# A change to a kernel

A Trainium2 kernel in raw Bass. Each change is traced through the code before it is run; then its result is given, and at the end why.

## The inputs

From the reference program:

~~~python
D_MODEL = 2048
BATCH = 1
SEQ = 512
DEPTH = 1
D_MIX = D_MODEL
NSA_HEADS = 8
NSA_KV_HEADS = 2
NSA_GROUP = NSA_HEADS // NSA_KV_HEADS
NSA_HEAD_DIM = 128
NSA_WIDTH = NSA_HEADS * NSA_HEAD_DIM
NSA_KV_WIDTH = NSA_KV_HEADS * NSA_HEAD_DIM
CMP_BLOCK = 32
CMP_STRIDE = 16
SLC_BLOCK = 64
SLC_TOP_N = 16
WINDOW = 512
SLC_QBLK = 64
WIN_QBLK = 128
RWKV_WIDTH = D_MIX - NSA_WIDTH
RWKV_HEAD_DIM = 64
RWKV_HEADS = RWKV_WIDTH // RWKV_HEAD_DIM
DECAY_LORA = 64
AAA_LORA = 64
SHIFT_COLS = 3 * RWKV_WIDTH + DECAY_LORA + AAA_LORA
NUM_BUCKETS = 32
MAX_DISTANCE = 1024
NORM_EPS = 1e-6
RWKV_GN_EPS = 64e-5
COL_Q = NSA_WIDTH
COL_KV = 6 * NSA_KV_WIDTH
COL_GATE = 3 * NSA_HEADS
COL_ZA = NSA_WIDTH
COL_ZB = RWKV_WIDTH
IN_COLS = COL_Q + COL_KV + COL_GATE + COL_ZA + SHIFT_COLS + COL_ZB
DEPTH_2 = 2
CHUNK = 64
Q_BLOCK = 128
N_MIXERS = 2
EPS = 1e-6
A_HEADS = 16
A_NOPE = 128
A_ROPE = 64
A_QK = A_NOPE + A_ROPE
A_V = 128
A_Q_LORA = 512
A_KV_LORA = 512
A_WIDTH = A_HEADS * A_V
def setup_inputs(seed=0):
    out = dict(first_inputs(seed))
    for name, value in second_inputs(seed + 1).items():
        if name != "x":
            out[name + "_2"] = value
    return out
def setup_inputs(seed=0):
    import zlib
    import numpy as np
    out = dict(_drawn_inputs(seed))
    spreads = {}
    factors = {'cmp_pos_k': 8.0,
     'rwkv_ln_b': 3.672,
     'a_norm_2': 8.0,
     'a_q_norm_2': 8.0,
     'a_kv_norm_2': 8.0,
     'a_q_gain_2': 8.0,
     'a_k_gain_2': 8.0,
     'b_norm_2': 4.89,
     'b_q_gain_2': 8.0,
     'b_k_gain_2': 8.0,
     'b_lambda_q2_2': 36.07,
     'b_lambda_k2_2': 9.693,
     'b_subln_2': 178.058,
     'b_lambda_q1_2': 2.824,
     'b_lambda_k1_2': 5.071}
    for name, (base, spread) in spreads.items():
        noise = np.random.default_rng([zlib.crc32(name.encode()), seed]).standard_normal(out[name].shape)
        drawn = base * np.exp(spread * noise) if base else spread * noise
        out[name] = __import__('jax').numpy.asarray(drawn.astype(out[name].dtype))
    for name, factor in factors.items():
        out[name] = (out[name] * factor).astype(out[name].dtype)
    return out
~~~

## The kernel

This version passes the check below. Parts that the changes do not touch are left out, as marked.

~~~python
from contextlib import ExitStack, contextmanager
import numpy as np
import concourse.bass as bass
from concourse import mybir
F32 = mybir.dt.float32
F32R = mybir.dt.float32r
I32 = mybir.dt.int32
ALU = mybir.AluOpType
ACT = mybir.ActivationFunctionType
AX = mybir.AxisListType.X
P = 128
T = 512
TB = T // P
# ... lines 14 to 18 left out
NH, NKV, HD = 8, 2, 128
# ... lines 20 to 27 left out
NBUCKET, MAXDIST = 32, 1024
# ... lines 29 to 33 left out
AH, AV = 16, 128
# ... lines 35 to 49 left out
    at, out = 0, {}
# ... lines 51 to 54 left out
def constants():
# ... lines 56 to 59 left out
        at, w = cols[name]
# ... lines 61 to 90 left out
    half = NBUCKET // 2
    large = half + (np.log(nf / np.float32(half)) / np.float32(np.log(MAXDIST / half)) * np.float32(half)).astype(np.int32)
    b = np.where(nd < half, nd, np.minimum(large, NBUCKET - 1))
# ... lines 94 to 103 left out
        at = base
# ... lines 105 to 124 left out
class Kernel:
    def __init__(self, nc, ctx, dram):
# ... lines 127 to 129 left out
        at = [aligned(nc)]
# ... lines 131 to 134 left out
        self.XL = self.sb("XL", [P, KT, T], F32R)
        self.RESR = nc.alloc_sbuf_tensor_at("RESR", [P, KT, T], F32R, offset=at[0])
        self.XHF = nc.alloc_sbuf_tensor_at("XHF", [P, KT, T], F32, offset=at[1])
        self.XLF = nc.alloc_sbuf_tensor_at("XLF", [P, KT, T], F32, offset=at[2])
        self.XHT, self.XLT = ([x[:, c, :] for c in range(KT)] for x in (self.XH, self.XL))
# ... lines 140 to 142 left out
        self.CR = nc.alloc_sbuf_tensor_at("CR", [P, 3, T], F32R, offset=at[3] + 4 * cc["bones"][0])
        self.PRM = self.sb("PRM", [P, 2 * P])
        at.append(aligned(nc))
        self.STG = self.sb("STG", [P, 2, T])
        self.STGR = nc.alloc_sbuf_tensor_at("STGR", [P, 2, T], F32R, offset=at[4])
        at = aligned(nc)
# ... lines 149 to 154 stand in the diff
        self.ONESR = self.sb("ONESR", [P, P], F32R)
        self.PSB = [ctx.enter_context(nc.psum_tensor(f"PS{i}", [P, T], F32)) for i in range(8)]
        self.PROJ = nc.dram_tensor("proj_scratch", [NPROJ, P, T], F32).ap()
        self.RESD = nc.dram_tensor("residual_scratch", [KT, P, T], F32).ap()
# ... lines 159 to 202 left out
        at, n = self.cc[name]
# ... lines 204 to 207 left out
        at, out = 0, []
# ... lines 209 to 215 left out
def f32(ap):
    return ap.bitcast(F32)
# ... lines 218 to 224 left out
        at = 0
# ... lines 226 to 243 left out
def start(k, st, res_out):
# ... lines 245 to 269 left out
    with k.block() as block:
# ... lines 271 to 342 left out
        def _(act):
            A = nc.scalar.activation
            def to_high(c):
                act.wait_ge(turned, c + 1)
                A(k.XH[:, c, :], TURN[c % 4][:, :], ACT.Copy, scale=k.prm("pre_g", c)).then_inc(high, 1)
            def copy(c):
                act.wait_ge(low, c + 1)
                A(k.RES[:, c, :], TURN[c % 4][:, :], ACT.Copy).then_inc(a_copied, 1)
# ... lines 351 to 370 left out
        def _(dve):
# ... lines 372 to 377 left out
            def to_low(c):
                dve.wait_ge(high, c + 1)
                V.scalar_tensor_tensor(out=k.XL[:, c, :], in0=TURN[c % 4][:, :], scalar=k.prm("pre_g", c), in1=f32(k.XH[:, c, :]), op0=ALU.mult, op1=ALU.subtract).then_inc(low, 1)
# ... lines 381 to 398 left out
class Stream:
# ... lines 400 to 427 left out
        at = 0
# ... lines 429 to 431 left out
    def split_high(self, act, n):
# ... lines 433 to 437 left out
        self.nc.scalar.activation(self.shaped(self.high, n), self.shaped(self.raw, n), ACT.Copy).then_inc(self.s_high, 1)
    def split_low(self, dve, n):
# ... lines 440 to 442 left out
        self.nc.vector.tensor_tensor(self.shaped(self.low, n), self.shaped(self.raw, n), f32(self.shaped(self.high, n)), ALU.subtract).then_inc(self.s_low, 1)
# ... lines 444 to 447 left out
        mm = self.nc.tensor.matmul
# ... lines 449 to 459 left out
        mm = self.nc.tensor.matmul
# ... lines 461 to 474 left out
        mm = self.nc.tensor.matmul
# ... lines 476 to 485 left out
        mm = self.nc.tensor.matmul
# ... lines 487 to 513 left out
    for half in (0, 8):
# ... lines 515 to 517 left out
        for half in (0, 8):
# ... lines 519 to 522 left out
        self.at = [0, 0, at]
# ... lines 524 to 539 left out
def nsa(k, st, tiles, ntile, res_out):
# ... lines 541 to 544 left out
    PTS = room.tiles(2 * TB)
    PT = [PTS[:, br * TB:(br + 1) * TB, :] for br in range(2)]
    W1 = PTS.rearrange("p a t -> p (a t)").rearrange("p (l e) -> p l e", e=P)
    VTF = room.take(4 * TB * HD)
    VT = VTF.rearrange("p (r g b d) -> p r g b d", r=2, g=NKV, b=TB)
    FB = VTF[:, 0:T + P]
# ... lines 551 to 558 left out
        at = l // STRIDE
# ... lines 560 to 572 left out
    NI, HG = 3 * TB, NH // NKV
# ... lines 574 to 587 left out
    ev_out = [k.sem(f"nsa_stored{j}") for j in range(2)]
# ... lines 589 to 606 left out
    with k.block() as block:
        @block.sync
        def _(sp):
# ... lines 610 to 617 left out
            def bias_row():
                sp.wait_ge(fb_c, 2)
                sp.dma_start(k.FBIAS, FB[0:NH, :]).then_inc(fb_out, 16)
# ... lines 621 to 625 left out
            def store(t):
                sp.wait_ge(evac_d, t + 1)
                j = features.index(t) % 2
                sp.dma_start(k.PROJ[tiles[t][1], :, :], EV[:, j, :]).then_inc(ev_out[j], 16)
# ... lines 630 to 651 left out
            def pair_inputs():
                sp.wait_ge(s_b, NI * 5)
                pair, low_rank, wa = first_pair_inputs(k)
                for c in (R0, K0, V0, WA0):
                    m = features.index(where[c])
                    sp.wait_ge(ev_out[m % 2], 16 * (m // 2) + 16)
# ... lines 658 to 672 left out
            for j in range(2):
                sp.wait_ge(ev_out[j], 16 * len(features[j::2]))
# ... lines 675 to 684 left out
        def _(pe):
# ... lines 686 to 754 left out
            def values(v):
                h, br = divmod(v, 3)
                O, g = B[4 + h % 2], h // HG
# ... lines 758 to 792 left out
        def _(act):
# ... lines 794 to 810 left out
            def copy(n):
# ... lines 812 to 815 left out
                if br == 2:
                    w = wid(n)
                    A(PTC[0:w, tb * P:(tb + 1) * P], B[2 + n % 2][0:w, 0:P], ACT.Copy).then_inc(s_pt, 1)
                else:
                    A(PT[br][:, 0:tb + 1, tb * P:(tb + 1) * P], B[2 + n % 2][:, 0:(tb + 1) * P].rearrange("p (b t) -> p b t", t=P), ACT.Copy).then_inc(s_pt, 1)
            def high(h):
# ... lines 822 to 824 left out
                A(r32(HL[:, 0, :]), TM, ACT.Copy).then_inc(s_xh, 1)
            act.wait_ge(z0, 4)
            for n, name in enumerate(("pos_k", "pos_v")):
                A(phases(KV[n][:, 2, :])[:, 0:CMP // STRIDE, :], by_phase(k.PRM[:, PC[name]:PC[name] + CMP]), ACT.Copy).then_inc(pos_c, 1)
# ... lines 829 to 854 left out
        def _(dve):
            V = nc.vector
            TTn, STT, TS = V.tensor_tensor, V.scalar_tensor_tensor, V.tensor_scalar
            def evac(t):
# ... lines 859 to 878 left out
                elif kind == "feature":
                    m = features.index(t)
                    if m >= 2:
                        dve.wait_ge(ev_out[m % 2], 16 * (m // 2))
# ... lines 883 to 903 left out
            def bias_rows():
                dve.wait_ge(fb_mm, 2)
                V.tensor_copy(FB[0:NH, 0:T], B[0][0:NH, :]).then_inc(fb_c, 1)
                V.tensor_copy(FB[0:NH, T:T + P], B[1][0:NH, 0:P]).then_inc(fb_c, 1)
# ... lines 908 to 927 left out
            def turned_values(n):
# ... lines 929 to 932 left out
                else:
                    V.tensor_copy(VT[:, n // 2, n % 2, :, :], src).then_inc(v_c, 1)
# ... lines 935 to 967 left out
            def low(h):
                dve.wait_ge(s_xh, h + 1)
                TTn(r32(HL[:, 1, :]), TM, HL[:, 0, :], ALU.subtract).then_inc(s_xl, 1)
# ... lines 971 to 1004 left out
class Marks:
    def __init__(self, k, tag, **order):
        self.order = {e: {n: j + 1 for j, n in enumerate(names)} for e, names in order.items()}
        self.sem = {e: k.sem(f"{tag}_{e}") for e in order}
        self.n = {e: len(names) for e, names in order.items()}
        self.next = dict.fromkeys(order, 0)
    def wait(self, eng, i, *steps):
        for s in steps if i >= 0 else ():
            e, name = s.split(".")
            eng.wait_ge(self.sem[e], i * self.n[e] + self.order[e][name])
    def did(self, instruction, e, name):
        assert self.order[e][name] == self.next[e] % self.n[e] + 1, (e, name, self.next[e] % self.n[e])
        self.next[e] += 1
        instruction.then_inc(self.sem[e], 1)
def rwkv(k, st, tiles, first, OU):
# ... lines 1020 to 1052 left out
    NL = len(LEVELS)
# ... lines 1054 to 1056 left out
    heads, halves, levels = range(2), range(2), range(1, NL)
    A_, B_, K_, V_ = 1, 2, 3, 4
# ... lines 1059 to 1100 left out
    def blk(b):
        return slice(b * P, (b + 1) * P)
# ... lines 1103 to 1114 left out
    with k.block() as block:
# ... lines 1116 to 1643 left out
        def _(dve):
# ... lines 1645 to 1648 left out
            TTn(M[:, 0, :], WA[:, 0:T], WA[:, 1:T + 1], ALU.subtract).then_inc(w_m, 1)
# ... lines 1650 to 1912 left out
class Angles:
# ... lines 1914 to 1944 left out
    def turns(self, dve, shift):
        V, ANG, KF, KI = self.k.nc.vector, self.ANG, self.KF, self.KI
        TWO_PI = float(2 * np.pi)
        c1 = 6.28125
        c2 = float(np.float32(np.floor((TWO_PI - c1) * 2 ** 21) / 2 ** 21))
        c3 = float(TWO_PI - c1 - c2)
# ... lines 1951 to 1954 left out
        for c in (c1, c2, c3):
# ... lines 1956 to 1958 left out
    def wrap(self, dve, out):
        V, ANG, KF = self.k.nc.vector, self.ANG, self.KF
        TWO_PI = float(2 * np.pi)
# ... lines 1962 to 1975 left out
def mixed_out(k, st, OU, angles, YL):
    nc = k.nc
    Y = k.AR[:, 8 * T:24 * T].rearrange("p (c t) -> p c t", t=T)
    SQ, ACC = k.STG, k.AR[:, 30 * T:31 * T]
# ... lines 1980 to 1989 left out
    with k.block() as block:
# ... lines 1991 to 2021 left out
        def _(act):
            nc.scalar.activation(k.XH[:, KT - 1, :], YL, ACT.Copy).then_inc(m_hi, 1)
# ... lines 2024 to 2052 left out
        def _(dve):
            nc.vector.memset(EPSC, EPS).then_inc(m_eps, 1)
            dve.wait_ge(m_hi, 1)
            nc.vector.tensor_tensor(k.XL[:, KT - 1, :], YL, f32(k.XH[:, KT - 1, :]), ALU.subtract).then_inc(m_lo, 1)
# ... lines 2057 to 2083 left out
def latent_units(st, w, wq, wkv, w_out):
# ... lines 2085 to 2091 left out
    NP = AH // 2
# ... lines 2093 to 2106 left out
    for i in range(1, NP):
# ... lines 2108 to 2112 left out
    VU[NP - 1] = kv_unit(NP - 1, P)
# ... lines 2114 to 2116 left out
def latent(k, st, units, res_out):
    nc, d = k.nc, k.d
    B, C = k.PSB, k.c
    heads, steps, halves = range(2), range(TB), range(2)
    NP = AH // 2
# ... lines 2122 to 2130 left out
    KNH, KNL, QNH = ([k.EXTR[:, 2 * n + j, :] for j in halves] for n in range(3))
    QRH = k.EXTR[:, 6, :]
    QNL = [k.ARR[:, j, :] for j in halves]
    QRL, KRH, KRL = (k.ARR[:, n, :] for n in (2, 3, 4))
    take(5 * T)
    KF, KRF, QRF, SGT = tiles(2), take(T), take(T), tiles(2)
    take(T)
    SQ, SWS = tiles(3), take(T)
    XA, XB = (x[:, 0:8, :] for x in (k.XHF, k.XLF))
    S_ = XA[:, 0:4, :].rearrange("p (j e) t -> p j e t", j=2)
    Z = [XA[:, 4:6, :], XA[:, 6:8, :]]
# ... lines 2142 to 2147 stand in the diff
    DM, COS, SIN = k.angles()
    RAW = k.AR[:, 8 * T:16 * T].rearrange("p (a t) -> p a t", t=T)
    GT, SG, RN = k.STG, (SGT[:, 0, :], SGT[:, 1, :]), SWS
    Y = k.AR[:, 8 * T:24 * T].rearrange("p (c t) -> p c t", t=T)
    FIRST = [B[2], B[3], B[5], B[6]]
    CH_, CL = ([k.RESR[:, 8 * x + c, :] for c in range(8)] for x in halves)
    XO = {1: (k.XHT[8:], k.XLT[8:]), 0: (CH_, CL)}
    RT = [COS, SIN] + [DM[:, b, :] for b in range(TB)]
    SQO, ACC = k.STG, KPR
    NHI = [k.XHT[c] for c in range(8)] + [k.XLT[c] for c in range(8)]
    NLO = [k.ARR[:, c, :] for c in range(KT)]
    SB, TBK, OB, FB, MB = B[0:2], B[2:4], B[4], B[5:7], B[7]
    OBK = (MB, FB[0], FB[1])
    TURNED, COLS = (MB, SB[0]), KPR[:, 0:TB * KT]
    AU, KU, QRU, QNU, VU, OU = units
    AT = 25
    UT = KU[1]
    N = Marks(k, "mlap",
              pe=["k0", "k1", "kt0", "kt1", "rk0", "rk1", "qr", "qn0", "qn1", "qns"],
              act=["sk0", "sk1", "rootk", "kh0", "kh1", "krh", "sqr", "sq0", "sq1", "rootq"],
# ... lines 2168 to 2176 stand in the diff
        st.by[QNU[i]] = lambda eng, i=i: N.wait(eng, i, "pe.qn1")
        st.by[VU[i]] = lambda eng, i=i: V_.wait(eng, i, "pe.b")
    O = Marks(k, "mlao", pe=["v0", "v1"], dve=["o0", "o1", "lo"], act=["hi"])
    kp_q, kp_s, kp_m, kp_c, gk = (k.sem("kpe_" + x) for x in ("square", "step", "mul", "sums", "gains"))
    a_evac, a_sig, a_sq, a_sum, a_col, a_mean, a_root, a_rec, a_spread, a_norm, a_hi, a_lo = (k.sem("lat_" + x) for x in (
        "evacuated", "sigmoid", "squares", "summed", "columns", "mean", "root", "recip", "spread", "normed", "hi", "lo"))
    ev_out = [k.sem(f"lat_stored{j}") for j in halves]
# ... lines 2184 to 2188 left out
    def bank_of(t):
        return FIRST[t] if t < 4 else TBK[t % 2]
    z_in = [k.sem(f"mla_gate_in{j}") for j in halves]
# ... lines 2192 to 2196 left out
    def blk(b):
        return slice(b * P, (b + 1) * P)
    def half(j):
        return slice(j * 2 * P, (j + 1) * 2 * P)
    def slot(i):
        return 8 + 2 * i if i < 4 else 2 * (i - 4)
    def spilled(i):
        return 4 <= i < NP - 2
    NSPILL = NP - 6
    with k.block() as block:
        @block.sync
        def _(sp):
            def gate_store(g):
                sp.wait_ge(a_gate, g + 1)
                sp.dma_start(k.PROJ[AG0 + g, :, :], GT[:, g % 2, :]).then_inc(ev_out[g % 2], 16)
            def gates(i):
                if i >= 2:
                    O.wait(sp, i - 2, "dve.lo")
# ... lines 2215 to 2218 left out
                for j in halves:
                    sp.wait_ge(ev_out[j], 16 * i + 16)
                sp.dma_start(Z[i % 2], k.PROJ[AG0 + 2 * i:AG0 + 2 * i + 2, :, :].rearrange("c p t -> p c t")).then_inc(z_in[i % 2], 16)
            def spill(i):
                O.wait(sp, i, "dve.lo")
                for x, buf in enumerate((HI, Z[i % 2])):
                    sp.dma_start(k.MIXD[x][slot(i):slot(i) + 2, :, :].rearrange("c p t -> p c t"), buf).then_inc(o_spill, 16)
            def back():
                V_.wait(sp, NP - 1, "pe.b")
                sp.wait_ge(o_spill, 32 * NSPILL)
                for x in halves:
                    sp.dma_start(f32(k.RESR[:, 8 * x:8 * x + 2 * NSPILL, :]), k.MIXD[x][0:2 * NSPILL, :, :].rearrange("c p t -> p c t")).then_inc(x_back, 16)
            def residual(n):
# ... lines 2232 to 2234 left out
                elif n == 2:
                    S.wait(sp, NP - 1, "dve.b31")
# ... lines 2237 to 2245 left out
            for t in range(2, AT):
                for h in halves:
# ... lines 2248 to 2255 left out
            gate_store(2 * NP - 1)
            gates(0)
            for i in range(NP):
# ... lines 2259 to 2262 left out
                if i + 1 < NP:
                    gates(i + 1)
                st.load(sp, UT + 4 * i + 6)
                if i == NP - 1:
# ... lines 2267 to 2270 left out
            for n in range(KT):
                for m in halves:
                    if UT + 4 * NP + 4 + 2 * n + m < OU[KT - 1, 0] + 5:
                        st.load(sp, UT + 4 * NP + 4 + 2 * n + m)
# ... lines 2275 to 2280 left out
        def _(pe):
            mm = nc.tensor.matmul
            ident = C("ident")
            def key(i, e):
# ... lines 2285 to 2289 left out
                N.did(st.features(pe, KU[i], FB[e][:, :], e * P, CH_, CL, 4), "pe", f"k{e}")
            def sums(src, at, n=1):
                for tb in steps:
                    last = mm(MB[:, at + tb * n:at + (tb + 1) * n], src[:, blk(tb)], C("cmask") if n == 2 else C("ones", 0, 1), start=True, stop=True)
                return last
            def keys_turned(i, e):
# ... lines 2296 to 2300 left out
                    if i == 0:
                        pe.wait_ge(kp_c, 1)
                for tb in steps:
                    last = nc.tensor.transpose(MB[:, blk(tb)], KF[:, e, blk(tb)], ident)
                N.did(last, "pe", f"kt{e}")
# ... lines 2306 to 2312 stand in the diff
            def rotary(i):
                N.wait(pe, i, "dve.kr0")
                N.did(st.features(pe, QRU[i], FB[0][:, :], 0, CH_, CL, 0), "pe", "qr")
            def query(i, e):
                if e:
# ... lines 2318 to 2320 left out
                N.did(st.features(pe, QNU[i], FB[1 - e][:, :], e * P, CH_, CL, 0), "pe", f"qn{e}")
# ... lines 2322 to 2326 left out
            def value(i, j):
                if i + 1 < NP:
# ... lines 2329 to 2331 left out
                V_.did(st.tokens(pe, VU[i], FB[j], (2 * j, 2 * j + 1), CH_, CL, 4), "pe", "ab"[j])
            def scores(i, u):
# ... lines 2334 to 2341 left out
                for e in heads:
                    mm(SB[e][:, :], QNH[e][:, blk(u)], KNH[e], start=True, stop=False)
                    mm(SB[e][:, :], QNH[e][:, blk(u)], KNL[e], start=False, stop=False)
                    mm(SB[e][:, :], QNL[e][:, blk(u)], KNH[e], start=False, stop=False)
                for q, x in ((QRH, KRH), (QRH, KRL), (QRL, KRH)):
                    for e in heads:
                        last = mm(SB[e][:, :], q[rows(e), blk(u)], x[rows(e), :], start=False, stop=(q is QRL))
                S.did(last, "pe", f"s{u}")
            def turned(i, u):
# ... lines 2351 to 2374 stand in the diff
                    if n == 0:
# ... lines 2376 to 2382 stand in the diff
                    pe.wait_ge(x_back, 32)
                elif n == 0 and part == 1:
                    O.wait(pe, NP - 1, "dve.lo")
                st.matmuls(pe, OU[n, h], OBK[n % 3], *XO[h], 0, h == 1, h == 0, part)
            def first_tiles():
                def ready(c):
# ... lines 2389 to 2391 left out
                    for b in steps:
                        last = nc.tensor.transpose(TURNED[c % 2][:, blk(b)], k.RES[:, c, blk(b)], ident)
                    last.then_inc(h_turn, 1)
                    pe.wait_ge(h_lo, c + 1)
                for h in halves:
                    st.pair(pe, (AU[0, h], AU[1, h]), TBK, k.XHT, k.XLT, 8 * h, h == 0, h == 1, ready)
            def tile(t):
                if t >= 4:
                    pe.wait_ge(a_evac, t - 3 if t < 6 else t - 1)
                for h in halves:
                    st.matmuls(pe, AU[t, h], bank_of(t), k.XHT, k.XLT, 8 * h, h == 0, h == 1)
                    if t == 2 and h == 0:
                        pe.wait_ge(h_rec, 2)
                        for b in steps:
                            last = nc.tensor.transpose(OB[:, blk(b)], RSA[:, blk(b)], ident)
# ... lines 2407 to 2414 left out
            def latent_sums(x):
                pe.wait_ge(a_sum, 4 * x + 4)
                for b in steps:
                    last = mm(SB[x][:, b:b + 1], RN[:, blk(b)], C("ones", 0, 1), start=True, stop=True)
                last.then_inc(a_col, 1)
            def latent_factors(x):
                pe.wait_ge(a_rec, 2 * x + 2)
                for b in steps:
                    last = nc.tensor.transpose(SB[x][:, blk(b)], RN[:, blk(b)], ident)
                last.then_inc(a_spread, 1)
            def rotary_key():
                pe.wait_ge(kp_q, 1)
                for tb in steps:
                    last = mm(MB[:, tb:tb + 1], SQ[:, 2, blk(tb)], C("cmask", 0, 1), start=True, stop=True)
# ... lines 2429 to 2439 left out
            for i in range(NP):
                q = i + 1
                more = q < NP
# ... lines 2443 to 2460 left out
                if more:
                    for e in heads:
# ... lines 2463 to 2481 left out
            values(NP - 1, 1)
# ... lines 2483 to 2489 left out
            S.wait(pe, NP - 1, "dve.b31")
# ... lines 2491 to 2493 left out
        def _(act):
            A = nc.scalar.activation
            def key_square(i, e):
                N.wait(act, i, f"pe.kt{e}")
                N.wait(act, i - 1, "pe.qns", "dve.meank")
                for tb in steps:
                    last = A(SQ[:, e, blk(tb)], MB[:, blk(tb)], ACT.Square, accum_out=KS[:, e * TB + tb:e * TB + tb + 1])
                N.did(last, "act", f"sk{e}")
            def rotary_square(i):
                N.wait(act, i, "dve.qg")
                N.wait(act, i - 1, "pool.sa0", "pool.sa1")
                N.did(A(SQ[:, 2, :], FB[0][:, :], ACT.Square), "act", "sqr")
            def query_square(i, e):
                N.wait(act, i, f"dve.cq{e}", f"pe.rk{e}")
                N.did(A(SQ[:, e, :], FB[1 - e][:, :], ACT.Square), "act", f"sq{e}")
            def key_high(i, e):
                N.wait(act, i, f"dve.kg{e}")
                S.wait(act, i - 1, "pe.s3")
                N.did(A(KNH[e], KF[:, e, :], ACT.Copy), "act", f"kh{e}")
            def swapped(x, e):
                r = 64 * e
                A(SWS[r:r + 32, :], x[r + 32:r + 64, :], ACT.Copy, scale=-1.0)
                return A(SWS[r + 32:r + 64, :], x[r:r + 32, :], ACT.Copy)
# ... lines 2517 to 2525 left out
            def rotary_key_high(i):
                N.wait(act, i, "dve.kr1")
                S.wait(act, i - 1, "pe.s3")
                N.did(A(KRH, KRF, ACT.Copy), "act", "krh")
            def rotary_high(i):
                W.wait(act, i, "dve.qa")
                S.wait(act, i - 1, "pe.s3")
                W.did(A(QRH, QRF, ACT.Copy), "act", "qrh")
            def root(i, x):
                at = 0 if x == "k" else 2 * TB
                N.wait(act, i, "dve.mean" + x)
                N.did(A(RS[:, at:at + 2 * TB], RM[:, at:at + 2 * TB], ACT.Sqrt), "act", "root" + x)
# ... lines 2538 to 2544 stand in the diff
                    x = S_[:, u % 2, e, :]
                    S.wait(act, i, f"dve.m{u}{e}")
                    S.did(A(x, x, ACT.Exp, bias=MX[:, j:j + 1], accum_out=MX[:, 4 + j:5 + j]), "act", f"x{u}{e}")
            def copy(i, u):
                if u == 0:
                    O.wait(act, i - 1, "pe.v1")
                if u == 2:
# ... lines 2552 to 2558 stand in the diff
                    if spilled(i - 1):
                        act.wait_ge(o_spill, 32 * (i - 4))
                    x = r32(HI)
                else:
                    if i >= 4:
                        V_.wait(act, NP - 1, "pe.b")
                    x = k.XH[:, slot(i):slot(i) + 2, :] if i < 4 else k.RESR[:, slot(i):slot(i) + 2, :]
                O.did(A(x, Z[i % 2], ACT.Copy), "act", "hi")
# ... lines 2567 to 2580 left out
            def split_ahead(x):
                for c in range(4 * x, 4 * x + 4):
                    act.wait_ge(a_norm, c + 1)
                    A(CH_[c], RAW[:, c, :], ACT.Copy).then_inc(a_hi, 1)
# ... lines 2585 to 2588 left out
            def residual_high(n):
                added(act, n)
                A(k.XHT[n], k.RES[:, n, :], ACT.Copy, scale=k.prm("a_norm", n)).then_inc(h_hi, 1)
            def residual_square(n):
                act.wait_ge(h_turn, n + 1)
                for b in steps:
                    last = A(GT[:, n % 2, blk(b)], TURNED[n % 2][:, blk(b)], ACT.Square, accum_out=COLS[:, b * KT + n:b * KT + n + 1])
# ... lines 2596 to 2613 left out
            for t in range(2, AT):
                for h in halves:
# ... lines 2616 to 2627 left out
            for i in range(NP):
                q = i + 1
                more = q < NP
                exps(i, 0)
                st.split_high(act, UT + 4 * i + 3)
                if 1 <= i < NP - 1:
# ... lines 2634 to 2668 left out
            high(NP - 1)
            last = UT + 4 * NP + 3
            for n in range(KT):
# ... lines 2672 to 2678 left out
                A(NHI[n], RT[n % 6], ACT.Copy, scale=k.prm("b_norm", n)).then_inc(o_hi, 1)
        @block.gpsimd
        def _(pool):
# ... lines 2682 to 2686 left out
            for x in halves:
# ... lines 2688 to 2695 left out
            for i in range(NP):
                N.wait(pool, i - 1, "pool.sa1")
                for e in heads:
                    N.wait(pool, i, f"act.kh{e}")
                    S.wait(pool, i - 1, "pe.s3")
                    N.did(Pt(KNL[e], KF[:, e, :], f32(KNH[e]), ALU.subtract), "pool", f"kl{e}")
                N.wait(pool, i, "act.krh")
                N.did(Pt(KRL, KRF, f32(KRH), ALU.subtract), "pool", "krl")
# ... lines 2704 to 2707 left out
                W.did(Pt(QRL, QRF, f32(QRH), ALU.subtract), "pool", "qrl")
                W.wait(pool, i, "pool.qrl")
                rotary_added(i, 1)
            N.wait(pool, NP - 1, "pool.sa1")
# ... lines 2712 to 2719 left out
        def _(dve):
# ... lines 2721 to 2724 left out
            def key_copy(i, e):
                N.wait(dve, i, f"pe.k{e}")
                N.wait(dve, i - 1, f"pool.kl{e}")
                do(f"ck{e}", V.tensor_copy(KF[:, e, :], FB[e][:, :]))
            def query_copy(i, e):
                N.wait(dve, i, f"pe.qn{e}")
                S.wait(dve, i - 1, "pe.s3")
                do(f"cqh{e}", V.tensor_copy(QNH[e], FB[1 - e][:, :]))
                N.wait(dve, i, f"dve.cqh{e}")
                do(f"cq{e}", TTn(QNL[e], FB[1 - e][:, :], f32(QNH[e]), ALU.subtract))
# ... lines 2735 to 2738 left out
            def key_diagonals(i):
# ... lines 2740 to 2742 left out
                for e in heads:
                    r = RS[:, e * TB:(e + 1) * TB].unsqueeze(2).broadcast_to([P, TB, P])
                    do(f"dg{e}", V.tensor_copy(SQ[:, e, :].rearrange("p (b t) -> p b t", t=P), r))
            def keys(i):
                N.wait(dve, i - 1, "pool.krl")
                for e in heads:
                    N.wait(dve, i, f"pe.rk{e}")
                    x = KF[:, e, :]
                    do(f"kg{e}", STT(out=x, in0=x, scalar=GK, in1=FB[e][:, :], op0=ALU.mult, op1=ALU.mult))
                    do(f"kr{e}", TTn(KRF[rows(e), :], KPR[rows(e), :], FB[e][rows(e), :], ALU.mult))
            def rotary_gain(i):
                N.wait(dve, i, "pe.qr")
                W.wait(dve, i - 1, "pool.qrl")
                do("qg", TS(QRF, FB[0][:, :], k.prm("q_gain", 1), None, ALU.mult))
# ... lines 2757 to 2770 left out
            def bias(i, u):
                S.wait(dve, i, f"pe.s{u}")
                N.wait(dve, i, "dve.rq")
                for e in heads:
                    j = 2 * (u % 2) + e
                    x = S_[:, u % 2, e, :]
                    if u < 2:
                        R.wait(dve, i - 1, f"pe.t{u + 2}{e}")
                    else:
                        R.wait(dve, i, f"pe.t{u - 2}{e}")
# ... lines 2781 to 2784 left out
            def scale(i, u):
                for e in heads:
                    j = 2 * (u % 2) + e
                    x = S_[:, u % 2, e, :]
                    S.wait(dve, i, f"act.x{u}{e}")
# ... lines 2790 to 2795 stand in the diff
                    dve.wait_ge(z_in[i % 2], 16 * (i // 2) + 16)
                z = Z[i % 2][:, :, half(j)]
                O.did(TTn(z, OB[:, :].rearrange("p (e q) -> p e q", e=2), z, ALU.mult), "dve", f"o{j}")
            def low(i):
                O.wait(dve, i, "act.hi")
                x = slice(slot(i), slot(i) + 2)
                if spilled(i):
                    O.did(TTn(r32(Z[i % 2]), Z[i % 2], HI, ALU.subtract), "dve", "lo")
                elif i < 4:
                    O.did(TTn(k.XL[:, x, :], Z[i % 2], f32(k.XH[:, x, :]), ALU.subtract), "dve", "lo")
                else:
                    O.did(TTn(k.RESR[:, 8 + slot(i):10 + slot(i), :], Z[i % 2], f32(k.RESR[:, x, :]), ALU.subtract), "dve", "lo")
# ... lines 2808 to 2811 left out
            def out_low(n):
                dve.wait_ge(o_hi, n + 1)
                STT(out=NLO[n], in0=RT[n % 6], scalar=k.prm("b_norm", n), in1=f32(NHI[n]), op0=ALU.mult, op1=ALU.subtract).then_inc(o_lo, 1)
            def evac(t):
                g = t - KPE_TILE - 1
                st.used(dve, AU[t, 1])
                if g >= 2:
                    dve.wait_ge(ev_out[g % 2], 16 * (g // 2))
# ... lines 2820 to 2825 left out
            def residual(n):
                STT(out=Y[:, n, :], in0=Y[:, n, :], scalar=k.prm("post_g", n), in1=OB[:, :], op0=ALU.mult, op1=ALU.mult).then_inc(h_y, 1)
# ... lines 2828 to 2830 left out
            def residual_low(n):
                dve.wait_ge(h_hi, n + 1)
                STT(out=k.XLT[n], in0=k.RES[:, n, :], scalar=k.prm("a_norm", n), in1=f32(k.XHT[n]), op0=ALU.mult, op1=ALU.subtract).then_inc(h_lo, 1)
# ... lines 2834 to 2843 left out
            def row_spread():
                dve.wait_ge(h_spread, 1)
                V.tensor_copy(RSA, OB[:, :]).then_inc(h_rec, 1)
# ... lines 2847 to 2858 left out
            def split_behind(x):
                for c in range(4 * x, 4 * x + 4):
                    dve.wait_ge(a_hi, c + 1)
                    TTn(CL[c], RAW[:, c, :], f32(CH_[c]), ALU.subtract).then_inc(a_lo, 1)
# ... lines 2863 to 2897 left out
            for t in range(2, AT):
                for h in halves:
# ... lines 2900 to 2912 left out
            for i in range(NP):
                q = i + 1
                more = q < NP
# ... lines 2916 to 2924 left out
                st.split_low(dve, UT + 4 * i + 3)
                if 1 <= i < NP - 1:
                    low(i - 1)
                if more:
                    st.split_low(dve, UT + 4 * i + 4)
# ... lines 2930 to 2947 stand in the diff
                    query_factors(q)
# ... lines 2949 to 2959 stand in the diff
            for n in range(KT):
                for u in range(last, OU[n, 0] + 4):
                    st.split_low(dve, u)
                last = max(last, OU[n, 0] + 4)
# ... lines 2964 to 2969 left out
def diff_units(st, w, w_out):
    U0 = len(st.units)
    for h in range(BH):
        for c0 in (BQ0, BK0):
            for c in range(2):
                for half in (0, 8):
                    st.add(w, (c0 + 2 * h + c) * P, half, 8)
        for q in range(4):
            st.add(w, (BV0 + 2 * h) * P, 4 * q, 4, 2 * P)
        for c in range(2):
            for half in (0, 8):
                st.add(w, (BG0 + 2 * h + c) * P, half, 8)
    order = [(n, h) for h in range(2) for n in range(NFIRST)] + [(n, h) for n in range(NFIRST, KT) for h in range(2)]
    return U0, {(n, h): st.add(w_out, n * P, 8 * h, 8) for n, h in order}
def layer3(k, st, units, carry):
# ... lines 2985 to 2988 left out
    XH, XL, ACC = carry
# ... lines 2990 to 3006 left out
    DM, PT = tiles(TB), tiles(TB)
    PTH, PTL = k.XH[:, 12:16, :], k.EXTR[:, 2:6, :]
# ... lines 3009 to 3011 left out
    VTH = [[values_of(k.XL[:, 12 + 2 * j + c, :]) for c in HALF] for j in HALF]
    VTL = [[values_of(x) for x in pair] for pair in ((k.CR[:, 0, :], k.CR[:, 1, :]), (k.CR[:, 2, :], k.EXTR[:, 6, :]))]
    SQ, HL = tiles(2, 2), tiles(4, 2)
    SQH, SQL, TMH, TML = k.STGR, k.SQR, k.EXTR[:, 1, :], k.EXTR[:, 0, :]
# ... lines 3016 to 3022 left out
    PI, CI = PT[:, 0, :].bitcast(I32), PT[:, 1, :].bitcast(I32)
    PF, CF, ANG = PT[:, 2, :], PT[:, 3, :], TM[:, 0, :]
# ... lines 3025 to 3027 left out
    FB, SB, TBK, OB, MB = B[0:2], B[2:4], B[4], B[5:7], B[7]
    OUB = [*FB, *OB, MB]
    OUTD = [nc.dram_tensor(f"diff_out_{x}", [KT, P, T], F32).ap() for x in ("hi", "lo")]
    BACK = [(k.XH[:, 0:4, :], 0), (k.XH[:, 4:8, :], 1), (k.XL[:, 0:4, :], 2)]
# ... lines 3032 to 3047 left out
    def blk(b):
        return slice(b * P, (b + 1) * P)
# ... lines 3050 to 3053 left out
    def ob(b):
        return OB if b + 1 < BH else SB
# ... lines 3056 to 3062 left out
    with k.block() as block:
        @block.sync
        def _(sp):
# ... lines 3066 to 3079 left out
            for hi, g in BACK:
                st.used(sp, U0 + NPU - (1 if g == 2 else 2))
                lo = f32(k.ARR[:, 4 * g:4 * g + 4, :])
# ... lines 3083 to 3107 left out
        def _(pe):
            mm = nc.tensor.matmul
            def tile(p, i):
# ... lines 3111 to 3113 left out
                for h in HALF if t else (1,):
                    st.matmuls(pe, U0 + 2 * t + h, FB[t % 2], XH, XL, 8 * h, h == 0, h == 1)
            def scores(a, u):
# ... lines 3117 to 3119 left out
                for c in HALF:
                    if nth(a, u):
                        pe.wait_ge(v_bias, 2 * nth(a, u) - 1 + c)
                    mm(SB[c][:, :], QNH[c][:, blk(u)], KNH[c], start=True, stop=False)
                    mm(SB[c][:, :], QNH[c][:, blk(u)], KNL[c], start=False, stop=False)
                    mm(SB[c][:, :], QNL[c][:, blk(u)], KNH[c], start=False, stop=True).then_inc(p_scores, 1)
            def turned(a, u):
# ... lines 3127 to 3129 left out
                for b in range(TB):
                    last = nc.tensor.transpose(TBK[:, blk(b)], place(a, u)[:, 0, blk(b)], C("ident"))
                last.then_inc(p_turned, 1)
            def values(b, halves=HALF):
# ... lines 3134 to 3139 left out
                for j in halves:
                    out = ob(b)[j][:, :]
                    for x in range(TB):
                        vh, vl = (v[b % 2][x // 2][:, x % 2, blk(j)] for v in (VTH, VTL))
                        mm(out, vh, PTH[:, x, :], start=(x == 0), stop=False)
                        mm(out, vh, PTL[:, x, :], start=False, stop=False)
                        last = mm(out, vl, PTH[:, x, :], start=False, stop=(x == TB - 1))
# ... lines 3147 to 3163 left out
            def queries_turned(p, c):
# ... lines 3165 to 3169 left out
                for b in range(TB):
                    last = nc.tensor.transpose(MB[:, blk(b)], QF[:, c, blk(b)], C("ident"))
                last.then_inc(p_qt, 1)
            def key_factors(p):
# ... lines 3174 to 3177 left out
                for c in HALF:
                    pe.wait_ge(g_sqlo, 2 * p + c + 1)
                    mm(OB[c][:, :], k.ONESR[:, :], SQH[:, c, :], start=True, stop=False)
                    mm(OB[c][:, :], k.ONESR[:, :], SQL[:, c, :], start=False, stop=True).then_inc(p_rk, 1)
# ... lines 3182 to 3190 left out
            def row_norm():
                mm(OB[0][:, :], C("ones"), ACC, start=True, stop=True).then_inc(p_rs, 1)
# ... lines 3193 to 3287 left out
        def _(pool):
            Pt = nc.gpsimd.tensor_tensor
            def out_squares(b):
# ... lines 3291 to 3295 left out
                Pt(TML, TM[:, 0, :], f32(TMH), ALU.subtract).then_inc(g_olo, 1)
            for p in range(BH):
                if p >= 2:
                    out_squares(p - 2)
                for c in HALF:
                    pool.wait_ge(a_sqhi, 2 * p + c + 1)
                    Pt(SQL[:, c, :], SQ[:, c, :], f32(SQH[:, c, :]), ALU.subtract).then_inc(g_sqlo, 1)
        @block.scalar
        def _(act):
# ... lines 3305 to 3312 left out
            def copy(a, u):
# ... lines 3314 to 3318 left out
                Ac(PTH[:, :, blk(u)], TBK[:, :].rearrange("p (b t) -> p b t", t=P), ACT.Copy).then_inc(a_pt, 1)
# ... lines 3320 to 3331 left out
            def square_high(p, c):
# ... lines 3333 to 3335 left out
                Ac(SQH[:, c, :], SQ[:, c, :], ACT.Copy).then_inc(a_sqhi, 1)
            def query_high(p):
                if p:
                    act.wait_ge(p_scores, NS * p)
                for c in HALF:
                    act.wait_ge(v_evac, evacs(p, c))
                    Ac(QNH[c], QF[:, c, :], ACT.Copy).then_inc(a_qhi, 1)
            def key_high(p):
                if p:
                    act.wait_ge(p_scores, NS * p)
                for c in HALF:
                    act.wait_ge(v_key, 2 * p + c + 1)
                    Ac(KNH[c], KF[:, c, :], ACT.Copy).then_inc(a_khi, 1)
            def root(p):
# ... lines 3350 to 3353 left out
                for c in HALF:
                    act.wait_ge(p_rk, 2 * p + c + 1)
                    Ac(SQ[:, c, :], OB[c][:, :], ACT.Sqrt, scale=1.0 / HD, bias=LM[:, 6:7]).then_inc(a_kroot, 1)
# ... lines 3357 to 3370 left out
            def high(b):
                for j in HALF:
# ... lines 3373 to 3380 left out
                    Ac(x, TM[:, j, :], ACT.Copy).then_inc(a_hi, 1)
            def out_copy(n):
# ... lines 3383 to 3385 left out
                Ac(OC[n % 2], TBK[:, :].rearrange("p (b c) -> p b c", c=P), ACT.Copy).then_inc(a_oc, 1)
# ... lines 3387 to 3477 left out
        def _(dve):
# ... lines 3479 to 3484 left out
            def lam():
                dve.wait_ge(a_lam, 1)
                TTn(LM[:, 4:5], LM[:, 3:4], LM[:, 2:3], ALU.subtract).then_inc(v_lam, 1)
# ... lines 3488 to 3509 left out
            def row_norm():
                dve.wait_ge(p_rs, 2)
                TS(RB, OB[0][:, :], 1.0 / D, EPS, ALU.mult, ALU.add).then_inc(v_rs, 1)
                TS(RC, OB[1][:, 0:TB], 1.0 / D, EPS, ALU.mult, ALU.add).then_inc(v_rs, 1)
# ... lines 3514 to 3517 left out
            def evac(p, i):
                c = i % 2
                if i in (4, 5):
# ... lines 3521 to 3524 left out
                    for j in HALF:
                        b = 2 * c + j
                        TS(high[:, j, :], FB[c][:, 2 * P * j:2 * P * j + 2 * P], RC[:, b:b + 1], None, ALU.mult).then_inc(v_vhi, 1)
# ... lines 3528 to 3540 left out
                TTn(out, FB[c][:, :], RB, ALU.mult).then_inc(v_evac, 1)
# ... lines 3542 to 3545 left out
            def bias(a, u):
# ... lines 3547 to 3551 left out
                for c in HALF:
                    dve.wait_ge(p_scores, 2 * g + c + 1)
                    STT(out=place(a, u)[:, c, :], in0=SB[c][:, :], scalar=RQ[a % 2][:, c * TB + u:c * TB + u + 1], in1=DM[:, u, :], op0=ALU.mult, op1=ALU.subtract).then_inc(v_bias, 1)
# ... lines 3555 to 3585 left out
            def query_low(p):
                for c in HALF:
                    dve.wait_ge(a_qhi, 2 * p + c + 1)
                    TTn(QNL[c], QF[:, c, :], f32(QNH[c]), ALU.subtract).then_inc(v_qlo, 1)
            def key_low(p):
                for c in HALF:
                    dve.wait_ge(a_khi, 2 * p + c + 1)
                    TTn(KNL[c], KF[:, c, :], f32(KNH[c]), ALU.subtract).then_inc(v_klo, 1)
            def probs_low(a, u):
                dve.wait_ge(a_pt, nth(a, u) + 1)
                TTn(PTL[:, :, blk(u)], TBK[:, :].rearrange("p (b t) -> p b t", t=P), f32(PTH[:, :, blk(u)]), ALU.subtract).then_inc(v_ptl, 1)
# ... lines 3597 to 3606 left out
            def low(b):
                for j in HALF:
                    dve.wait_ge(a_hi, 2 * b + j + 1)
                    if b >= BH - 2:
                        TTn(XL[2 * b + j], TM[:, j, :], f32(XH[2 * b + j]), ALU.subtract).then_inc(v_lo, 1)
                    else:
                        TTn(r32(HL[:, 2 + j, :]), TM[:, j, :], HL[:, j, :], ALU.subtract).then_inc(v_lo, 1)
# ... lines 3614 to 3729 left out
    last = diff_units(st, dram["b_w_in_2"][0, :, :], dram["b_w_out_2"][0, :, :])
# ... lines 3731 to 3762 left out
~~~

## The check

Each version is built for the chip and then run in the instruction-level simulator with its race detector on. The run must end, and the outputs must be finite and agree with the reference within bounds. A version can fail by a data race, a semaphore race, a deadlock, NaN or inf, wrong values, a read of memory that it has not written, or a refusal by the build. The simulator fills memory that was never written with NaN and refuses most reads of bytes that still belong to an earlier tile.

## Change 1, to the kernel above

~~~diff
--- before.py
+++ after.py
@@ -149,6 +149,7 @@
         self.AR = self.sb("AR", [P, ARENA])
         self.ARR = nc.alloc_sbuf_tensor_at("ARR", [P, KT, T], F32R, offset=at + 4 * 8 * T)
         self.SQR = nc.alloc_sbuf_tensor_at("SQR", [P, 2, T], F32R, offset=at + 4 * 24 * T)
+        self.RSR = nc.alloc_sbuf_tensor_at("RSR", [P, T], F32R, offset=at + 4 * 31 * T)
         at = aligned(nc)
         self.EXT = self.sb("EXT", [P, EXTRA, T])
         self.EXTR = nc.alloc_sbuf_tensor_at("EXTR", [P, EXTRA, T], F32R, offset=at)
@@ -2142,6 +2143,10 @@
     PT = XB[:, 0:4, :].rearrange("p a t -> p (a t)").rearrange("p (e b q) -> p e b q", e=2, b=TB)
     VT = XB[:, 4:6, :].rearrange("p a t -> p (a t)").rearrange("p (b n) -> p b n", b=TB)
     HI = XB[:, 6:8, :]
+    PTR = k.XL[:, 0:4, :].rearrange("p a t -> p (a t)").rearrange("p (e b q) -> p e b q", e=2, b=TB)
+    VTR = k.XL[:, 4:6, :].rearrange("p a t -> p (a t)").rearrange("p (b n) -> p b n", b=TB)
+    PTL = [x.rearrange("p a t -> p (a t)").rearrange("p (b q) -> p b q", b=TB) for x in (k.ARR[:, 9:11, :], k.STGR)]
+    VTL = [x.rearrange("p (b n) -> p b n", b=2) for x in (k.ARR[:, 11, :], k.RSR)]
     KPR, RSA = (k.AR[:, n * T:(n + 1) * T] for n in (30, 31))
     RM, RS, RQ, KS = take(24, 1), take(16, 1), [take(8, 1), take(8, 1)], take(8, 1)
     MX, GK, KPC = take(12, 1), take(1, 1), take(TB, 1)
@@ -2168,9 +2173,9 @@
               pool=["kl0", "kl1", "krl", "sa0", "sa1"],
               dve=["ck0", "ck1", "meank", "reck", "dg0", "dg1", "kg0", "kr0", "kg1", "kr1", "qg", "cqh0", "cq0", "cqh1", "cq1", "meanq", "recq", "rq"])
     W = Marks(k, "mlar", dve=["sws", "qc", "qa"], act=["sw", "qrh"], pool=["qrl"])
-    V_ = Marks(k, "mlav", pe=["a", "b"], act=["a", "b"])
+    V_ = Marks(k, "mlav", pe=["a", "b"], act=["a", "b"], dve=["a", "b"])
     S = Marks(k, "mlas", pe=[f"s{u}" for u in steps], dve=[f"{x}{u}{e}" for u in steps for e in heads for x in "bm"], act=[f"x{u}{e}" for u in steps for e in heads])
-    R = Marks(k, "mlat", dve=[f"{x}{u}{e}" for u in steps for e in heads for x in "rp"], pe=[f"t{u}{e}" for u in steps for e in heads], act=[f"c{u}{e}" for u in steps for e in heads])
+    R = Marks(k, "mlat", dve=[f"{x}{u}{e}" for u, xs in ((0, "rp"), (1, "rp"), (0, "l"), (2, "rp"), (1, "l"), (2, "l"), (3, "rp"), (3, "l")) for e in heads for x in xs], pe=[f"t{u}{e}" for u in steps for e in heads], act=[f"c{u}{e}" for u in steps for e in heads])
     for i in range(NP):
         st.by[KU[i]] = lambda eng, i=i: N.wait(eng, i, "pe.k1")
         st.by[QRU[i]] = lambda eng, i=i: N.wait(eng, i, "pe.qr")
@@ -2306,7 +2311,7 @@
             def key_factors(i, e):
                 N.wait(pe, i, f"dve.dg{e}")
                 if i:
-                    V_.wait(pe, i - 1, f"act.{'ab'[e]}")
+                    V_.wait(pe, i - 1, f"dve.{'ab'[e]}")
                 for tb in steps:
                     last = nc.tensor.transpose(FB[e][:, blk(tb)], SQ[:, e, blk(tb)], ident)
                 N.did(last, "pe", f"rk{e}")
@@ -2351,24 +2356,27 @@
                 for e in heads:
                     R.wait(pe, i, f"dve.p{u}{e}")
                     if u:
-                        R.wait(pe, i, f"act.c{u - 1}{e}")
+                        R.wait(pe, i, f"dve.l{u - 1}{e}")
                     elif i:
-                        R.wait(pe, i - 1, f"act.c3{e}")
+                        R.wait(pe, i - 1, f"dve.l3{e}")
                     else:
                         pe.wait_ge(a_evac, AT)
                     for b in range(TB):
                         last = nc.tensor.transpose(TBK[e][:, blk(b)], S_[:, u % 2, e, blk(b)], ident)
                     R.did(last, "pe", f"t{u}{e}")
             def values(i, j):
-                R.wait(pe, i, f"act.c{2 * j + 1}1")
-                V_.wait(pe, i, "act.b")
+                R.wait(pe, i, f"dve.l{2 * j + 1}1")
+                V_.wait(pe, i, "dve.b")
                 if j:
                     O.wait(pe, i, "dve.o0")
                 else:
                     O.wait(pe, i - 1, "dve.o1")
                 for e in heads:
                     for b in range(TB):
-                        last = mm(OB[:, half(e)], VT[:, b, blk(e)], PT[:, e, b, :], start=(b == 0), stop=(b == TB - 1))
+                        vh, vl, ph, pl = VTR[:, b, blk(e)], VTL[b // 2][:, b % 2, blk(e)], PTR[:, e, b, :], PTL[e][:, b, :]
+                        mm(OB[:, half(e)], vh, ph, start=(b == 0), stop=False)
+                        mm(OB[:, half(e)], vh, pl, start=False, stop=False)
+                        last = mm(OB[:, half(e)], vl, ph, start=False, stop=(b == TB - 1))
                 O.did(last, "pe", f"v{j}")
             def out_unit(n, h, part=None):
                 if h == 1 and n < 3:
@@ -2376,7 +2384,7 @@
                         N.wait(pe, NP - 1, "dve.meanq")
                         O.wait(pe, 3, "dve.lo")
                     else:
-                        V_.wait(pe, NP - 1, f"act.{'ab'[n - 1]}")
+                        V_.wait(pe, NP - 1, f"dve.{'ab'[n - 1]}")
                 elif h == 1:
                     pe.wait_ge(o_evac, n - 2)
                 elif n == 0 and part == 0:
@@ -2538,7 +2546,7 @@
             def value_copy(i, j):
                 V_.wait(act, i, "pe." + "ab"[j])
                 O.wait(act, i - 1, "pe.v1")
-                V_.did(A(VT[:, 2 * j:2 * j + 2, :], FB[j][:, :].rearrange("p (b n) -> p b n", b=2), ACT.Copy), "act", "ab"[j])
+                V_.did(A(VTR[:, 2 * j:2 * j + 2, :], FB[j][:, :].rearrange("p (b n) -> p b n", b=2), ACT.Copy), "act", "ab"[j])
             def exps(i, u):
                 for e in heads:
                     j = 2 * (u % 2) + e
@@ -2552,7 +2560,7 @@
                     O.wait(act, i, "pe.v0")
                 for e in heads:
                     R.wait(act, i, f"pe.t{u}{e}")
-                    R.did(A(PT[:, e, :, blk(u % 2)], TBK[e][:, :].rearrange("p (b t) -> p b t", t=P), ACT.Copy), "act", f"c{u}{e}")
+                    R.did(A(PTR[:, e, :, blk(u % 2)], TBK[e][:, :].rearrange("p (b t) -> p b t", t=P), ACT.Copy), "act", f"c{u}{e}")
             def high(i):
                 O.wait(act, i, "dve.o1")
                 if spilled(i):
@@ -2790,6 +2798,22 @@
                     R.did(V.reciprocal(MX[:, 8 + j:9 + j], MX[:, 4 + j:5 + j]), "dve", f"r{u}{e}")
                     R.wait(dve, i, f"dve.r{u}{e}")
                     R.did(TS(x, x, MX[:, 8 + j:9 + j], None, ALU.mult), "dve", f"p{u}{e}")
+            def turned_low(i, u):
+                if i == 0 and u == 0:
+                    for j in halves:
+                        dve.wait_ge(ev_out[j], 16 * NP)
+                if u == 0:
+                    O.wait(dve, i - 1, "pe.v1")
+                if u == 2:
+                    O.wait(dve, i, "pe.v0")
+                for e in heads:
+                    R.wait(dve, i, f"act.c{u}{e}")
+                    x = PTL[e][:, :, blk(u % 2)]
+                    R.did(TTn(x, TBK[e][:, :].rearrange("p (b t) -> p b t", t=P), f32(PTR[:, e, :, blk(u % 2)]), ALU.subtract), "dve", f"l{u}{e}")
+            def value_low(i, j):
+                V_.wait(dve, i, "act." + "ab"[j])
+                O.wait(dve, i - 1, "pe.v1")
+                V_.did(TTn(VTL[j], FB[j][:, :].rearrange("p (b n) -> p b n", b=2), f32(VTR[:, 2 * j:2 * j + 2, :]), ALU.subtract), "dve", "ab"[j])
             def output(i, j):
                 O.wait(dve, i, f"pe.v{j}")
                 if j == 0:
@@ -2930,18 +2954,24 @@
                 scale(i, 1)
                 if not more:
                     st.split_low(dve, UT + 4 * i + 4)
+                turned_low(i, 0)
                 bias(i, 2)
                 if more:
                     key_means(q)
                     scale(i, 2)
+                    value_low(i, 0)
+                    turned_low(i, 1)
                     key_diagonals(q)
+                    value_low(i, 1)
                     keys(q)
                     bias(i, 3)
                     output(i, 0)
                     rotary_gain(q)
+                    turned_low(i, 2)
                     scale(i, 3)
                     st.split_low(dve, UT + 4 * i + 5)
                     query_copy(q, 0)
+                    turned_low(i, 3)
                     rotary_turn(q)
                     st.split_low(dve, UT + 4 * i + 6)
                     query_copy(q, 1)
@@ -2949,11 +2979,16 @@
                 else:
                     st.split_low(dve, UT + 4 * i + 5)
                     scale(i, 2)
+                    value_low(i, 0)
+                    turned_low(i, 1)
+                    value_low(i, 1)
                     low(i - 1)
                     bias(i, 3)
                     output(i, 0)
+                    turned_low(i, 2)
                     st.split_low(dve, UT + 4 * i + 6)
                     scale(i, 3)
+                    turned_low(i, 3)
             output(NP - 1, 1)
             low(NP - 1)
             last = UT + 4 * NP + 3
~~~

### Trace

1. Hunks in order.
- New alias `RSR`, F32R, at `at + 4 * 31 * T`: bytes of `AR[:, 31T:32T]`, which are `RSA`.
- New views: `PTR` = `XL[:, 0:4]`, `VTR` = `XL[:, 4:6]` (F32R names of the bytes of `PT`, `VT`); `PTL` = `ARR[:, 9:11]`, `STGR`; `VTL` = `ARR[:, 11]`, `RSR`.
- `V_` gains dve marks a, b; `R` gains dve marks `l{u}{e}`.
- `key_factors`, `turned`, `values`, `out_unit`: PE waits move from act marks to dve marks; `values` issues three matmuls per block into `OB`.
- `value_copy`, `copy` write `VTR`, `PTR`.
- New `turned_low` (reads `TBK[e]`, `PTR`, writes `PTL`) and `value_low` (reads `FB[j]`, `VTR`, writes `VTL`), placed in both dve branches.

2. Order of the `R` dve marks. `did` asserts the order. Listed: r00 p00 r01 p01, r10 p10 r11 p11, l00 l01, r2/p2, l1, l2, r3/p3, l3; 24 names. Branch `more`: scale 0, scale 1, turned_low 0, scale 2, turned_low 1, turned_low 2, scale 3, turned_low 3. The last branch has the same sequence. `scale(i, 0)` stands in left-out lines before `scale(i, 1)`. `V_` dve runs a then b in both branches. The asserts hold.

3. Shapes and operand legality. `PTL[e]` is [P, 2, 512] regrouped to [P, 4, 256], matching `PTR[:, e]`; `PTL[e][:, :, blk(u % 2)]` is [P, 4, 128], as is the `TBK` view. `VTL[j]` is [P, 2, 256], matching `VTR[:, 2j:2j+2, :]` and the `FB[j]` view. Each subtract has one PSUM input and one SBUF input; the Trainium skill, PSUM — Partial Sum Buffer, allows VectorE one tensor input from PSUM. All matmul operands are F32R tensors written under their F32R names by act or dve. `values` reads `VTL[b // 2][:, b % 2, blk(e)]`: b = 3 gives `VTL[1][:, 1]`, token block 3, the low part of `VTR[:, 3]`. `RSR` ends at 32T, where `RSA` already ends.

4. Accumulation in `OB`. Head 0 runs its twelve matmuls, `start` on the first only, before head 1's `start=True` clears the bank's bits. Clearing leaves data, and head 0 adds nothing more. The sum vh·ph + vh·pl + vl·ph drops only the low-by-low term.

5. Does `ARR[:, 9:12]` collide with a live buffer? `ARR` starts at AR 8T. `QNL`, `QRL`, `KRH`, `KRL` are `ARR[0:5]` = 8T..13T, matched by `take(5 * T)`. Then KF 13T..15T, KRF 15T, QRF 16T, `SGT` 17T..19T, the unnamed `take(T)` 19T..20T, `SQ` 20T..23T, `SWS` 23T. So `ARR[9:11]` = 17T..19T is `SGT`, and `ARR[11]` is the spare tile. The arena start at 8T is inferred from the five aliases; its line is left out. `SG` serves the gate tiles in the projection phase. `turned_low(0, 0)` waits for `ev_out[j] >= 16 * NP` = 128: 16 gates alternate over two semaphores, 8 stores each, 8 × 16 = 128. Every store follows `a_gate`, so all gate work on `SG` is done. `Y` (8T..24T) belongs to the opening residual phase, and the dve reader `residual` precedes the loop, with dve's waits on `h_hi` in `residual_low`, behind act's `added`, between them.

6. `STGR` as `PTL[1]`. `GT = k.STG` is read by the `gate_store` DMAs; the same wait at 128 covers the last of them, `gate_store(15)` on `ev_out[1]`. That store is issued on sp before `gates(0)` and waits only on `a_gate`, so it does not depend on the attention loop and no cycle forms. Later `SQO = k.STG` is written in the output phase; its writer is left out. The printed `out_unit` waits `O.wait(pe, NP - 1, "dve.lo")` at n = 0, part 1, which follows pe.v1 through o1 and hi, so anything behind a completed output tile follows the last read of `PTL`.

7. `NLO = ARR[:, c]` for c = 9, 10, 11. `out_low` writes these on dve after `o_hi`, and dve has passed `output(NP - 1, 1)`, which waits for pe.v1. The PE reads are finished by then.

8. `RSR` over `RSA`. `RSA` is written by `row_spread` and transposed by PE in `tile(2)`. Its readers in `evac` are left out. The first write of `RSR` is `value_low(0, 1)`, behind act.b, behind pe.b, issued long after tile 2. On the dve side, `turned_low(0, 0)` precedes it, and waits on act.c00, pe.t00 and so `pe.wait_ge(a_evac, AT)`: all 25 evacuations are complete. No printed line reads `RSA` inside the head loop or after it.

9. PSUM banks. `TBK[e]`: act copy, then dve behind `act.c{u}{e}`, then the next transpose behind `dve.l{u-1}{e}`, or `l3` of the previous pair. `FB[j]`: act, dve behind act.a/b, then `key_factors` behind dve.a/b of `i - 1`; `out_unit` for banks `FB[0]`, `FB[1]` (n = 1, 2) waits on dve a, b of pair 7. For n = 0 `MB` is untouched. Each dve mark implies the act mark it replaced, so no removed wait loses an order.

10. Overwrites of `PTL` and `VTL`. u = 0 waits for pe.v1 of `i - 1`; u = 1 follows in dve order; u = 2 and 3 follow pe.v0 of `i`. `value_low` waits for pe.v1 of `i - 1`. `values(i, 0)` waits for l11, the last of l00..l11 on one dve semaphore, and dve.b; `values(i, 1)` waits for l31. For i = 3, l11 is mark 16, value 3 × 24 + 16 = 88. `low(3)` writes `XL` slot 14, outside `PTR`/`VTR`; spilled pairs use `HI` = `XB[6:8]`.

11. Deadlock. The PE and act sequences are left out, so the test uses data needs. t1 needs l0, placed right after `scale(i, 1)`; l0 needs c0 from t0, which needs only p0. t2 needs l1, placed after scale 2 and `value_low(i, 0)`. If PE issued t2 before the value matmul a, a cycle would form; `values(i, 0)` needs value b and act's `copy(i, 2)` waits on pe.v0, and `key_factors(q)` needs dve.a, so the values come before those, and likely before t2 too, which rests on the left-out PE order. `values(i, 0)` needs l11 and b, both before `output(i, 0)`. l2 needs c2, hence t2 (p2, l1) and v0, both earlier. t3 needs l2 and p3, adjacent. l3 stands before `rotary_turn(q)` and `query_copy(q, 1)`: a cycle arises if PE or act place something needing those ahead of t3 or c3, which the printed lines do not show.

12. Weighing. No printed line yields a certain fault. The riskiest new access is the write of `PTL[1]` over the staging buffer read by DMA, closed by `dve.wait_ge(ev_out[j], 16 * NP)`. Possible faults, in order: a cycle through the unseen PE and act orders at step 11, then an unseen use of `RSA` or `STG`. The version is expected to pass.

Verdict before the run: it passes the check (chance of passing: 77 in 100).

### Result

The version passed the check. It also gave the right result on a Trainium2 chip.

## Why change 1 passed

A near version read memory that it had not written, or went out of bounds:

~~~text
RuntimeError: Attempt to read data for sbuf tensor XLF_51 (id: 11) accessed memory that's potentially conflicting with
  - XL (line 184, 
~~~

From that version to this one:

~~~diff
--- before.py
+++ after.py
@@ -2810,9 +2810,9 @@
                     R.wait(dve, i, f"act.c{u}{e}")
                     x = PTL[e][:, :, blk(u % 2)]
-                    R.did(TTn(x, TBK[e][:, :].rearrange("p (b t) -> p b t", t=P), PT[:, e, :, blk(u % 2)], ALU.subtract), "dve", f"l{u}{e}")
+                    R.did(TTn(x, TBK[e][:, :].rearrange("p (b t) -> p b t", t=P), f32(PTR[:, e, :, blk(u % 2)]), ALU.subtract), "dve", f"l{u}{e}")
             def value_low(i, j):
                 V_.wait(dve, i, "act." + "ab"[j])
                 O.wait(dve, i - 1, "pe.v1")
-                V_.did(TTn(VTL[j], FB[j][:, :].rearrange("p (b n) -> p b n", b=2), VT[:, 2 * j:2 * j + 2, :], ALU.subtract), "dve", "ab"[j])
+                V_.did(TTn(VTL[j], FB[j][:, :].rearrange("p (b n) -> p b n", b=2), f32(VTR[:, 2 * j:2 * j + 2, :]), ALU.subtract), "dve", "ab"[j])
             def output(i, j):
                 O.wait(dve, i, f"pe.v{j}")
~~~

The change gives one range of bytes two names. `PT` and `VT` are views of `XLF`, the F32 alias allocated over `XL`; `PTR` and `VTR` are views of `k.XL` itself. After the change, act's `copy` and `value_copy` write these bytes as `PTR` and `VTR`, so the bytes belong to `XL`.

The rule comes from the check and the message: the simulator refuses most reads through one tensor of bytes last written through another that overlaps it. The near version subtracted `PT[:, e, :, blk(u % 2)]` and `VT[:, 2 * j:2 * j + 2, :]`, reading `XLF` over bytes just written as `XL`; the message names that pair, `XLF_51` against `XL`. It names no instruction; likely `turned_low(0, 0)`, which precedes every `value_low` on dve.

This version reads `f32(PTR[...])` and `f32(VTR[...])`. The bitcast changes the dtype and keeps the tensor `XL`, so writer and reader share a name. In the original kernel `PT` and `VT` were both written and read as `XLF`.

The reads were ordered in both versions, by `R.wait(dve, i, f"act.c{u}{e}")` and the `V_` wait on act. No chip run of the near version is shown; addresses and dtype are the same, so likely the same values.

The trace in hindsight. The forecast was right. One claim in step 11 is false: t0 does not need only p0. `turned` also waits on `dve.l3{e}` of the previous pair, or on `a_evac` for pair 0; both come earlier on dve, so the verdict stands. Steps 3, 5, 6, 9 and 10 carried it: legal operands, the wait at 8 × 16 = 128, each dve mark implying its act mark. Step 3 checked the tensor name for the matmul operands and did not check it for the subtracts' reads through `f32(PTR...)` and `f32(VTR...)`, where the near version broke; step 12 ranked the staging buffer riskiest instead. Steps 5 (arena start at 8T), 6 (`SQO` writer), 8 (`RSA` readers) and 11 (PE and act order) rested on left-out lines. The pass settles them for the check: no cycle, no race on `RSA` or `STG`.

To carry over. When a change moves a buffer's writer from one alias to another over the same SBUF bytes (`XLF` to `XL`), check that every reader of those bytes uses the writer's tensor, with a bitcast such as `f32(...)` where the dtype differs.
